# A change to a kernel

A Trainium2 kernel in raw Bass. Each change is traced through the code before it is run; then its result is given, and at the end why.

## The inputs

From the reference program:

~~~python
D_MODEL = 1024
BATCH = 1
SEQ = 256
DEPTH = 2
HEAD_DIM = 64
ATTN_Q_HEADS = 8
ATTN_KV_HEADS = 2
ATTN_GROUP = ATTN_Q_HEADS // ATTN_KV_HEADS
ATTN_WIDTH = ATTN_Q_HEADS * HEAD_DIM
ATTN_KV_WIDTH = ATTN_KV_HEADS * HEAD_DIM
WINDOW = 128
ATTN_BLOCK = 128
RWKV_HEADS = 8
RWKV_WIDTH = RWKV_HEADS * HEAD_DIM
DECAY_LORA = 64
ICLR_LORA = 64
GATE_LORA = 128
RWKV_SIZES = (RWKV_WIDTH, RWKV_WIDTH, RWKV_WIDTH, DECAY_LORA, ICLR_LORA, GATE_LORA)
RWKV_COLS = sum(RWKV_SIZES)
RWKV_LN_EPS = 64e-5
RET_HEADS = 8
RET_WIDTH = RET_HEADS * HEAD_DIM
RET_CHUNK = 128
ROPE_BASE = 10000.0
N_BRANCH = 3
IN_SIZES = (ATTN_WIDTH, ATTN_KV_WIDTH, ATTN_KV_WIDTH, RWKV_COLS,
            RET_WIDTH, RET_WIDTH, RET_WIDTH, RET_WIDTH, N_BRANCH * D_MODEL)
IN_WIDTH = sum(IN_SIZES)
D_FF = -((-8 * D_MODEL) // (3 * 256)) * 256
NORM_EPS = 1e-6
DEPTH_2 = 1
MIX_WIDTH = D_MODEL
MLSTM_WIDTH = MIX_WIDTH // 2
MLSTM_HEADS = 4
MLSTM_HEAD_DIM = MLSTM_WIDTH // MLSTM_HEADS
MLSTM_CHUNK = 128
def setup_inputs(seed=0):
    out = dict(first_inputs(seed))
    for name, value in second_inputs(seed + 1).items():
        if name != "x":
            out[name + "_2"] = value
    return out
def setup_inputs(seed=0):
    import zlib
    import numpy as np
    out = dict(_drawn_inputs(seed))
    spreads = {}
    factors = {'attn_q_norm_g': 8.0,
     'attn_k_norm_g': 8.0,
     'attn_sinks': 29.424,
     'rwkv_w2': 8.0,
     'rwkv_k_k': 7.343,
     'rwkv_k_a': 4.51,
     'rwkv_lnx_g': 4.644,
     'rwkv_lnx_b': 4.991,
     'b_ada_2': 2.696,
     'g_mix_2': 5.49,
     'conv_qk_b_2': 34.292,
     'mlstm_norm_g_2': 8.0,
     'conv_hy_b_2': 3.012,
     'hy_freq_2': 5.851,
     'hyena_norm_g_2': 8.0,
     'g_ffn_2': 5.645,
     'g_final_2': 8.007}
    for name, (base, spread) in spreads.items():
        noise = np.random.default_rng([zlib.crc32(name.encode()), seed]).standard_normal(out[name].shape)
        drawn = base * np.exp(spread * noise) if base else spread * noise
        out[name] = jnp.asarray(drawn.astype(out[name].dtype))
    for name, factor in factors.items():
        out[name] = (out[name] * factor).astype(out[name].dtype)
    return out
~~~

## The kernel

This version passes the check below. Parts that the changes do not touch are left out, as marked.

~~~python
import math
from contextlib import ExitStack
import numpy as np
import concourse.bass as bass
import concourse.mybir as mybir
from concourse.alu_op_type import AluOpType as ALU
F32 = mybir.dt.float32
U32 = mybir.dt.uint32
F32R = mybir.dt.float32r
ACT = mybir.ActivationFunctionType
AX = mybir.AxisListType.X
P = 128
T = 256
TT = T // P
D = 1024
KD = D // P
# ... lines 17 to 20 left out
F_FF = 2816
FB = F_FF // P
# ... lines 23 to 29 left out
B_AK, B_AV, B_R, B_K, B_V, B_LORA, B_GD, B_AQ, B_RQ, B_RK, B_RV, B_RG, B_GATE = (
# ... lines 31 to 35 left out
RING, SLOT = 3, 4096
RING_E = 6
LAYER_SLOTS, TWO_SLOTS, EXPERT_SLOTS = 45, 12, 12
START, TWO_BLOCKS = RING, 20
N_PROJ, N_ADA, N_MIX, N_OUT, N_FFN, N_DOWN = 30, 6, 12, 4, 22, 8
# ... lines 41 to 43 left out
Q_OUT = N_PROJ + N_ADA + 1 + N_MIX
Q_FFN = Q_OUT + N_OUT
Q_DOWN = Q_FFN + N_FFN
LAYER_BLOCKS = Q_DOWN + N_DOWN
S_ADA, S_MIX, S_OUT, S_FFN, S_DOWN = [15, 16, 17, 18, 20, 21], [19, 22, 23], 24, 26, 37
# ... lines 49 to 51 left out
for _s, _q in list(zip(S_ADA, Q_ADA)) + [(_s, _q[-1]) for _s, _q in zip(S_MIX, Q_MIX)]:
    SLOT_DONE[_s] = _q + 1
for _n in range(N_OUT // 2):
    SLOT_DONE[S_OUT + _n] = Q_OUT + 2 * _n + 2
for _n in range(N_FFN // 2):
    SLOT_DONE[S_FFN + _n] = Q_FFN + 2 * _n + 2
# ... lines 58 to 64 stand in the diff
BASE_LEVEL, LEVELS = 5, 7
BLOCK = 1 << BASE_LEVEL
GROUPS = 2 * TT
SPLIT_A = 8
SPLIT = list(range(SPLIT_A)) + list(range(S_OUT, LAYER_SLOTS))
C_ID, C_ONES, C_BD, C_PERM, C_DUP, C_COS, C_SIN = 0, 128, 256, 384, 512, 768, 1024
C_LVL = 1280
# ... lines 72 to 77 left out
PL_G1, PL_G2, PL_QN, PL_KN, PL_MU, PL_W0, PL_A0, PL_KK, PL_KA, PL_RK, PL_LG, PL_LB, PL_SINK = (
# ... lines 79 to 89 left out
def layer_constants():
# ... lines 91 to 104 left out
    for n in range(BASE_LEVEL, LEVELS):
        m = 1 << n
        at = C_LVL + (n - BASE_LEVEL) * P
        c[:, at:at + P] = (p // (2 * m) == f // (2 * m)) & (p // m % 2 == 0) & (f // m % 2 == 1)
# ... lines 109 to 165 left out
def build(nc, io):
    ctx = ExitStack()
    with ctx:
# ... lines 169 to 173 left out
        def rounded(name, within, column, shape):
            return nc.alloc_sbuf_tensor_at(name, [P] + shape, F32R, offset=place[within] + 4 * column)
        def sem(name):
            return ctx.enter_context(nc.semaphore(name))
        ring = sb("ring", [P, RING, SLOT])
        xT = sb("xT", [P, KD, T])
        hT = sb("hT", [P, KD, T])
# ... lines 181 to 183 left out
        proj = sb("proj", [P, 60, T])
        work = sb("work", [P, 16640])
# ... lines 186 to 193 left out
        PS = ctx.enter_context(nc.psum_tensor("PS", [P, 8, 512], F32))
        def w_(at, *dims):
# ... lines 196 to 198 left out
            v = work[:, at:at + n]
# ... lines 200 to 206 left out
        def banks(at, n, *dims):
            v = PS[:, at:at + n, :].rearrange("p a b -> p (a b)")
            if dims:
                m = 1
                for d in dims:
                    m *= d
                v = v[:, 0:m]
            if len(dims) == 2:
                v = v.rearrange("p (a b) -> p a b", b=dims[1])
            if len(dims) == 3:
                v = v.rearrange("p (a b c) -> p a b c", b=dims[1], c=dims[2])
            return v
# ... lines 219 to 229 left out
        GT, Y = w_(7168, HB, T), w_(8192, HB, T)
# ... lines 231 to 240 left out
        VRET, XR = w_(13312, TT, 512), w_(14336, HB, T)
        SQ, STD, RSTD = w_(5120, KD, T), w_(0, T), w_(256, T)
        HID = proj[:, 0:FB, :]
        SILU = proj[:, 24:28, :].rearrange("p a b -> p (a b)").rearrange("p (a b) -> p a b", b=512)
        high_0 = rounded("high_0", "work", 512, [SLOT])
        XU_H, XU_L = rounded("xu_h", "tri", 0, [KD, T]), rounded("xu_l", "tri", KD * T, [KD, T])
# ... lines 247 to 254 stand in the diff
            if n == 0:
                return high_0
            tile, first = (high_a, 0) if n < S_OUT else (high_f, S_OUT)
            return tile[:, (n - first) % 2, :]
        mod_rows = w_(15360, 512)
        MOD2 = mod[:, :].rearrange("p (l b n) -> p l n b", l=LAYERS, n=4)
        ring_full = [sem(f"ring_full{n}") for n in range(RING_E)]
        block_done = sem("block_done")
# ... lines 263 to 268 left out
        act_taken, dve_taken, silu_ready = sem("act_taken"), sem("dve_taken"), sem("silu_ready")
        high_ready, low_dve, low_pool, vec_order = sem("high_ready"), sem("low_dve"), sem("low_pool"), sem("vec_order")
# ... lines 271 to 278 left out
         rhs_ready, rhs_out, u_ready, u_out, y_ready, y_out, s_ready, st_ready, ln_in, ln_ss, ln_std, ln_rs, ln_wide, ob_ready,
         att_sq, att_ss, att_std, att_rs, att_wide, att_qk, att_tr, att_kv, sc_ready, sc_max, sc_exp, p_ready, pt_ready, pt_out, oa_ready, oa_out,
         rot_ready, rot_out, vr_ready, vr_out, dec_loaded, rs_ready, rs_out, oc_psum, oc_out, oc_sq, oc_ss, oc_std, oc_rs, oc_wide, oc_ready) = (L[n] for n in names)
        layer_sems = range(z_ready.num, oc_ready.num + 1)
        assert sorted(s.num for s in L.values()) == list(layer_sems)
        def done(l, q):
# ... lines 285 to 290 stand in the diff
            m = 1 << lev
            if len(x.shape) == 2:
                return x.rearrange("p (a s m) -> p a s m", s=2, m=m)[:, :, odd, :]
            return x.rearrange("p u (a s m) -> p u a s m", s=2, m=m)[:, :, :, odd, :]
        def hrow(h):
            return slice(HD * (h % 2), HD * (h % 2) + HD)
# ... lines 297 to 319 left out
        tok_high, tok_low = rounded("tok_high", "proj", 0, [TT, D]), rounded("tok_low", "proj", 49 * T, [TT, D])
        XS = proj[:, 8:24, :].rearrange("p e (k s) -> p e k s", s=CAP)
        XSE = proj[:, 24, :].rearrange("p (k s) -> p k s", s=CAP)
        PICK = rounded("pick", "proj", 25 * T, [TT, 512])
# ... lines 324 to 337 left out
        more_slots = w_(0, RING_E - RING, SLOT)
        def expert_slot(n):
            n %= RING_E
            return ring[:, n, :] if n < RING else more_slots[:, n - RING, :]
        def expert_full(e, n):
            base = FULLE if n % RING_E < RING else 0
# ... lines 344 to 352 left out
        S = {n: again[i - 1] if 0 < i <= len(again) else sem(n) for i, n in enumerate(names2)}
# ... lines 354 to 360 left out
        BASE2 = START + LAYERS * LAYER_BLOCKS
        FULL2 = 32 * LAYERS * LAYER_SLOTS // RING
        FULLE = FULL2 + 32 * TWO_SLOTS // RING
        IN2_ORDER = [(0, 512), (512, 512), (2048, 16), (1024, 512), (2064, 512), (2576, 512), (3088, 512), (1536, 512)]
        IN2_BLOCKS = [0, 4, None, 8, 16, 20, 24, 12]
        def second_sync(sp, load, by_rows):
            for n in range(TWO_SLOTS):
                if n < RING:
                    sp.wait_ge(block_done, BASE2 - (RING - 1 - n))
                else:
                    m = n - RING + 1
                    sp.wait_ge(block_done, BASE2 + (2 * m if m <= 8 else 16 + m - 8))
                s = n % RING
                if n < 8:
                    at, cols = IN2_ORDER[n]
                    by_rows(io["w_in_2"][0][:, at:at + cols], s, cols)
                else:
                    by_rows(io["w_out_2"][0][:, 256 * (n - 8):256 * (n - 7)], s, 256)
            sp.wait_ge(block_done, BASE2 + TWO_BLOCKS)
# ... lines 380 to 392 left out
            sp.dma_start(io["yT"].rearrange("(k p) t -> p k t", p=P), hT[:, :, :]).then_inc(out_done, 16)
# ... lines 394 to 396 left out
        def second_tensor(pe):
# ... lines 398 to 404 left out
            def four_columns(bank, src, signal):
                for b in range(4):
                    for t in range(TT):
                        c = TT * b + t
                        mm = nt.matmul(PS[:, bank, c:c + 1], src[:, b, P * t:P * (t + 1)], ones[:, 0:1], start=True, stop=True)
                mm.then_inc(signal, 1)
            def four_rows(bank, n):
                pe.wait_ge(r_rs, n)
                for b in range(4):
                    for t in range(TT):
                        c, at = TT * b + t, T * (b % 2) + P * t
                        mm = nt.transpose(PS[:, bank + b // 2, at:at + P], G_STAT[:, c:c + 1].broadcast_to([P, P]), ident)
                mm.then_inc(r_wide, 1)
            def product(q, weight, moving, kn, n_blocks=2, m=P, hyena_at=None):
# ... lines 419 to 428 left out
                mm.then_inc(block_done, 1)
            def project(lo, hi):
                for q in range(lo, hi):
                    n, half = q // 2, q % 2
                    s, cols = n % RING, IN2_ORDER[n][1]
                    if half == 0:
                        pe.wait_ge(ring_full[s], FULL2 + 32 * (n // RING + 1))
# ... lines 436 to 470 left out
            def mlstm():
# ... lines 472 to 479 left out
                for d in range(2):
                    for t in range(TT):
                        at = 4 * (2 * d + t)
# ... lines 483 to 537 left out
            def out():
                pe.wait_ge(cat_ready, 1)
                for n in range(4):
                    s = (8 + n) % RING
                    pe.wait_ge(ring_full[s], FULL2 + 32 * ((8 + n) // RING + 1))
# ... lines 543 to 626 left out
        def second_scalar(act):
# ... lines 628 to 642 left out
            def proj_out(lo, hi):
                for q in range(lo, hi):
                    act.wait_ge(block_done, BASE2 + q + 1)
                    at = IN2_BLOCKS[q // 2]
# ... lines 647 to 662 left out
            def filter_spectra(lo, hi):
                for i in range(lo, hi):
                    o, s, kt = i // 4, i // 2 % 2, i % 2
                    act.wait_ge(kf_ready, i + 1)
                    na.activation(KF[:, kt, o, s, :], PS[:, 4 + i % 4, :], ACT.Copy).then_inc(kf_out, 1)
# ... lines 668 to 681 left out
            na.activation(QK2, QK2, ACT.Silu).then_inc(conv_act, 1)
# ... lines 683 to 687 left out
            for t in range(TT):
                na.activation(VT2[:, t, :], PS[:, 6 + t, :], ACT.Copy).then_inc(m_out, 1)
            proj_out(8, 9)
            act.wait_ge(m_tr, 2)
            na.activation(small[:, 0:16], PS[:, 5, 0:16], ACT.Copy).then_inc(m_out, 1)
            act.wait_ge(rows_ready, 2)
            na.activation(EMR[0:H2], EMR[0:H2], ACT.Exp, scale=-1.0).then_inc(em_rows, 1)
            for h in range(H2):
                act.wait_ge(m_em, h + 1)
                na.activation(EMS.rearrange("p a b -> p (a b)"), PS[:, 4, :], ACT.Copy).then_inc(m_emo, 1)
# ... lines 698 to 700 left out
            for o in range(2):
                act.wait_ge(z_tr, o + 1)
                for t in range(TT):
                    na.activation(ZTOK[:, t, :], PS[:, 6 + t, :], ACT.Copy).then_inc(z_out, 1)
# ... lines 705 to 708 left out
            for i in range(4):
                t, g = i // 2, i % 2
                act.wait_ge(tok2, i + 1)
                na.activation(tok_high[:, t, 512 * g:512 * (g + 1)], PS[:, 4 + i, :], ACT.Copy).then_inc(tok2_out, 1)
# ... lines 713 to 715 left out
            na.activation(IG.rearrange("p a b -> p (a b)"), PS[:, 2, 0:32], ACT.Copy).then_inc(ix_out, 1)
            for k in range(KD):
                act.wait_ge(xs_psum, k + 1)
                na.activation(XS[:, :, k, :], banks(4 + k % 4, 1, EXPERTS, CAP), ACT.Copy).then_inc(xs_out, 1)
            with act.Fori(0, EXPERTS) as e:
                act.wait_ge(expert_slots, EXPERT_SLOTS * e + EXPERT_SLOTS + 4)
                na.activation(HSE, PS[:, 2, :], ACT.Silu).then_inc(hs_ready, 1)
                act.wait_ge(ht_ready, e + 1)
                na.activation(HTE, PS[:, 4, :], ACT.Copy).then_inc(ht_out, 1)
            root(3)
        def second_vector(dve):
            nv = nc.vector
            count = [0]
            def link(ins):
                count[0] += 1
                ins.then_inc(vec2, 1)
                dve.wait_ge(vec2, count[0])
# ... lines 733 to 738 left out
            def norm(n, gain, shift):
                root(n)
                for k in range(KD):
                    ins = nv.scalar_tensor_tensor(hT[:, k, :], xT[:, k, :], gain[:, k:k + 1], RSTD2, ALU.mult, ALU.mult)
                link(ins)
                for k in range(KD):
                    ins = nv.tensor_scalar(hT[:, k, :], hT[:, k, :], mod[:, shift + k:shift + k + 1], None, ALU.add)
                ins.then_inc(h2_ready, 1)
# ... lines 747 to 944 left out
            for n in range(4):
                dve.wait_ge(block_done, BASE2 + 16 + n + 1)
# ... lines 947 to 963 left out
        def _(sp):
# ... lines 965 to 974 left out
            for l in range(LAYERS):
                for n in range(LAYER_SLOTS):
                    if n >= RING:
                        sp.wait_ge(block_done, START + LAYER_BLOCKS * l + SLOT_DONE[n - RING])
                    else:
                        sp.wait_ge(block_done, START + LAYER_BLOCKS * l - (RING - 1 - n))
# ... lines 981 to 1002 left out
        def _(pool):
# ... lines 1004 to 1006 left out
            def low_parts(l, lo, hi):
                for j in range(lo, hi):
                    n = SPLIT[j]
                    c = slice(width(n) // 2, width(n))
                    w = ring[:, n % RING, c]
                    pool.wait_ge(high_ready, len(SPLIT) * l + j + 1)
                    pool.tensor_tensor(ring_low[:, n % RING, c], w, high(n)[:, c].bitcast(F32), ALU.subtract).then_inc(low_pool, 1)
            for l in range(LAYERS):
# ... lines 1015 to 1017 left out
                pool.wait_ge(block_done, done(l, UNSCALED - 1))
# ... lines 1019 to 1025 left out
                for n, at in enumerate((B_RQ, B_RK)):
                    x = proj[:, at:at + HB, :]
# ... lines 1028 to 1035 left out
                low_parts(l, SPLIT_A + 2, len(SPLIT))
            second_pool(pool)
        @block.tensor
        def _(pe):
            nt = nc.tensor
            def taken(l, q):
                if q >= 2:
                    pe.wait_ge(act_taken if BY_ACT[q - 2] else dve_taken, taken_at(l, q - 2))
                elif l:
                    pe.wait_ge(dve_taken, taken_at(l - 1, LAYER_BLOCKS + q - 2))
            def ada(l, n):
                q, s = Q_ADA[n], S_ADA[n] % RING
                pe.wait_ge(ring_full[s], full(l, S_ADA[n]))
                taken(l, q)
                for k in range(KD):
                    j = 32 * (k % 4)
                    mm = nt.matmul(PS[j:j + 32, bank(l, q), :], cond[:, k, 32 - n:64 - n], ring[:, s, 512 * k:512 * (k + 1)],
                                   start=(k < 4), stop=(k >= 4))
                mm.then_inc(block_done, 1)
            def ada_columns(l):
                taken(l, Q_COLS)
                pe.wait_ge(dve_taken, taken_at(l, Q_ADA[-1]))
                for b in range(4):
                    mm = nt.matmul(PS[:, bank(l, Q_COLS), N_ADA * b:N_ADA * (b + 1)], mod_rows[:, P * b:P * (b + 1)], con[:, C_SEL:C_SEL + N_ADA],
                                   start=True, stop=True)
                mm.then_inc(block_done, 1)
            def product(l, q, weight, moving, kn, n_blocks=2):
                taken(l, q)
                for b in range(n_blocks):
                    for k in range(kn):
                        mm = nt.matmul(PS[:, bank(l, q), T * b:T * (b + 1)], weight(b, k), moving(k), start=(k == 0), stop=(k == kn - 1))
                mm.then_inc(block_done, 1)
            def first_product(l, i, q, n, weight):
                j = SPLIT.index(n)
                m = 2 * l + i
                h, w = high(n), ring_low[:, n % RING, :]
                pe.wait_ge(high_ready, len(SPLIT) * l + j + 1)
                taken(l, q)
                early = 4 if m else 0
                norm_sums(m, 0, early)
                for b in range(2):
                    out = PS[:, bank(l, q), T * b:T * (b + 1)]
                    for k in range(KD):
                        if b == 0:
                            pe.wait_ge(xu_high, KD * m + k + 1)
                        c = weight(b, k)
# ... lines 1082 to 1087 left out
                    for k in range(KD):
                        c = weight(b, k)
                        nt.matmul(out, h[:, c:c + P], XU_L[:, k, :], start=False, stop=False)
                    if b == 0:
                        pe.wait_ge(low_dve, len(SPLIT) * l + j + 1)
                        if j:
                            pe.wait_ge(low_pool, (len(SPLIT) - 1) * l + j)
                    for k in range(KD):
                        c = weight(b, k)
                        mm = nt.matmul(out, w[:, c:c + P], XU_H[:, k, :], start=False, stop=(k == KD - 1))
                mm.then_inc(block_done, 1)
            def split_product(l, q, n, weight, high_x, low_x, kn, n_blocks=2, low_at=None, last_at=None):
                j = SPLIT.index(n)
                pe.wait_ge(low_dve, len(SPLIT) * l + j + 1)
                if j:
                    pe.wait_ge(low_pool, (len(SPLIT) - 1) * l + j)
                taken(l, q)
                h, w = high(n), ring_low[:, n % RING, :]
                for b in range(n_blocks):
                    out = PS[:, bank(l, q), T * b:T * (b + 1)]
                    for k in range(kn):
                        c = weight(b, k)
                        if last_at is not None and k in (0, kn - 4):
                            pe.wait_ge(dve_taken, taken_at(l, q - 3 if k == 0 else q - 1))
                        if last_at is not None and k == kn - 2:
                            pe.wait_ge(h_ready, last_at)
                        nt.matmul(out, h[:, c:c + P], high_x[:, k, :], start=(k == 0), stop=False)
                        nt.matmul(out, w[:, c:c + P], high_x[:, k, :], start=False, stop=False)
                    if b == 0 and low_at is not None:
                        pe.wait_ge(h_ready, low_at)
                    for k in range(kn):
# ... lines 1119 to 1124 stand in the diff
                        pe.wait_ge(sq_ready, 4 * m + k // 2 + 1)
                    mm = nt.matmul(PS[:, 2, 0:T], ones, SQ[:, k, :], start=(k == 0), stop=(k == KD - 1))
                if hi == KD:
                    mm.then_inc(ss_ready, 1)
            def project(l, lo, hi):
                for q in range(lo, hi):
                    s, half = q // 2 % RING, q % 2
                    if half == 0:
                        pe.wait_ge(ring_full[s], full(l, q // 2))
                    product(l, q, lambda b, k: ring[:, s, 512 * k + P * (2 * half + b):512 * k + P * (2 * half + b + 1)],
                            lambda k: hT[:, k, :], KD)
            def split_project(l, lo, hi):
                for q in range(lo, hi):
# ... lines 1138 to 1140 left out
                    elif q < UNSCALED:
                        split_product(l, q, q // 2, w, XU_H, XU_L, KD)
                    else:
                        if q == UNSCALED:
                            pe.wait_ge(h_ready, 7 * l + 1)
                        split_product(l, q, q // 2, w, XH_A, XL_A, KD, low_at=7 * l + 2 if q == UNSCALED else None)
            def head_columns(bank, src, blocks, signal):
                for b in range(blocks):
                    for t in range(TT):
                        c = 2 * (TT * b + t)
                        mm = nt.matmul(PS[:, bank, c:c + 2], src[:, b, P * t:P * (t + 1)], bd[:, 0:P:HD], start=True, stop=True)
                mm.then_inc(signal, 1)
            def head_rows(bank, wide, blocks, signal):
                for b in range(blocks):
                    for t in range(TT):
                        at = T * (b % 2) + P * t
                        mm = nt.transpose(PS[:, bank + b // 2, at:at + P], wide[:, b, P * t:P * (t + 1)], ident)
                mm.then_inc(signal, 1)
            def head_sums(bank, src, signal):
                for n in range(2):
                    mm = nt.matmul(PS[:, bank + n, :], bd, src[:, 2 * n:2 * n + 2, :].rearrange("p a b -> p (a b)"), start=True, stop=True)
# ... lines 1162 to 1231 left out
            def rwkv_levels(l):
                pe.wait_ge(q0_ready, GROUPS)
                pe.wait_ge(gram_taken, HEADS)
                for lev in range(BASE_LEVEL, LEVELS):
                    last = lev == LEVELS - 1
                    for pair in range(0, GROUPS, 2):
                        for g in (pair, pair + 1):
# ... lines 1239 to 1292 left out
            def attention(l):
# ... lines 1294 to 1311 left out
                for r, (t, heads) in enumerate(ROUNDS):
# ... lines 1313 to 1315 left out
                    for n, h in enumerate(heads):
                        at = n * w
                        mm = nt.matmul(PS[:, 2 + at // 512, at % 512:at % 512 + w], proj[hrow(h), B_AQ + h // 2, P * t:P * (t + 1)],
# ... lines 1319 to 1333 left out
            def rwkv_norm_and_retention(l):
                def rotate(n, at):
                    for b in range(2):
                        mm = nt.matmul(PS[:, 2 + 2 * n + b, :], perm, proj[:, at + 2 * b:at + 2 * b + 2, :].rearrange("p a b -> p (a b)"),
# ... lines 1338 to 1374 left out
            def mix(l, br, lo, hi):
                src, at, ready = ((proj, B_AQ, oa_out), (Y, 0, ob_ready), (proj, B_RQ, oc_ready))[br]
                s = S_MIX[br] % RING
                if lo == 0:
                    pe.wait_ge(ready, 3 if br == 0 else 1)
                    pe.wait_ge(ring_full[s], full(l, S_MIX[br]))
                for i in range(lo, hi):
                    product(l, Q_MIX[br][i], lambda b, k: ring[:, s, D * k + P * (2 * i + b):D * k + P * (2 * i + b + 1)],
                            lambda k: src[:, at + k, :], HB)
            def out(l):
# ... lines 1385 to 1391 stand in the diff
                        q, w = Q_FFN + 2 * n + g, lambda b, k: 2048 * g + 256 * k + P * b
                        if n + g == 0:
                            first_product(l, 1, q, S_FFN, w)
                        elif n == 0:
                            split_product(l, q, S_FFN, w, XU_H, XU_L, KD)
# ... lines 1397 to 1406 stand in the diff
                if l:
                    pe.wait_ge(layer_go, l)
                pe.wait_ge(const_loaded, 2 * 16)
                pe.wait_ge(lora_loaded, 16 * (l + 1))
                lora_products()
                split_project(l, 11, 12)
# ... lines 1413 to 1435 left out
            pe.wait_ge(dve_taken, taken_at(LAYERS - 1, LAYER_BLOCKS - 1))
# ... lines 1437 to 1439 left out
        def _(act):
            na = nc.scalar
            def proj_out(l, lo, hi):
                for q in range(lo, hi):
                    act.wait_ge(block_done, done(l, q))
                    f = ACT.Copy
                    if 2 * q >= B_GATE:
                        f = ACT.Sigmoid
                    elif 2 * q >= B_RG:
                        f = ACT.Silu
                    na.activation(proj[:, 2 * q:2 * q + 2, :].rearrange("p a b -> p (a b)"), PS[:, bank(l, q), :], f).then_inc(act_taken, 1)
            def high_weights(l, *slots):
                for n in slots:
                    act.wait_ge(ring_full[n % RING], full(l, n))
                    if n in (1, 2):
                        act.wait_ge(block_done, done(l, -1))
                    elif n - 2 in SPLIT:
                        act.wait_ge(block_done, done(l, SLOT_DONE[n - 2] - 1))
                    w = slice(0, width(n))
                    na.activation(high(n)[:, w], ring[:, n % RING, w], ACT.Copy).then_inc(high_ready, 1)
# ... lines 1460 to 1466 left out
            def lora_outputs():
# ... lines 1468 to 1473 left out
                for n in range(2):
                    na.activation(GT[:, 2 * n:2 * n + 2, :].rearrange("p a b -> p (a b)"), PS[:, 6 + n, :], ACT.Copy).then_inc(lora_out, 1)
            def rwkv_prep():
# ... lines 1477 to 1479 left out
                for t in range(TT):
                    na.activation(VTOK[:, t, :], PS[:, 4 + t, :], ACT.Copy).then_inc(tok_out, 1)
# ... lines 1482 to 1488 left out
            def rwkv_decayed():
                act.wait_ge(tok_ready, 2)
                for n in range(2):
                    na.activation(BKT[:, n, :], PS[:, 6 + n, :], ACT.Copy).then_inc(tok_out, 1)
            def rwkv_blocks_transposed(t):
                act.wait_ge(tq_ready, t + 1)
                for n in range(2):
                    g = 2 * t + n
                    na.activation(Q0[:, 4 * g:4 * g + 4, :].rearrange("p a b -> p (a b)"), PS[:, 6 + n, :], ACT.Copy).then_inc(q0_ready, 1)
            def rwkv_chunk(t):
                act.wait_ge(rhs_ready, t + 1)
                for odd in range(2):
                    na.activation(RHS[:, odd::2, :], banks(6 + odd, 1, HB, HD), ACT.Copy).then_inc(rhs_out, 1)
                act.wait_ge(u_ready, t + 1)
                na.activation(U[:, :, :].rearrange("p a b -> p (a b)"), PS[:, 2, :], ACT.Copy).then_inc(u_out, 1)
                act.wait_ge(y_ready, t + 1)
                na.activation(Y[:, :, P * t:P * (t + 1)], banks(3, 1, HB, P), ACT.Copy).then_inc(y_out, 1)
            def rwkv_norm():
# ... lines 1507 to 1509 left out
                for t in range(TT):
                    na.activation(VRET[:, t, :], PS[:, 6 + t, :], ACT.Copy).then_inc(vr_out, 1)
                act.wait_ge(ln_ss, 2)
                na.activation(LN_STAT, PS[:, 6, 0:4 * HB], ACT.Sqrt, bias=lnxc, scale=1.0 / HD).then_inc(ln_std, 1)
            def attention(l):
# ... lines 1515 to 1517 left out
                na.activation(VATT[:, :, :].rearrange("p a b -> p (a b)"), PS[:, 6, 0:T], ACT.Copy).then_inc(att_kv, 1)
                proj_out(l, 20, 22)
                act.wait_ge(att_tr, 2)
                na.activation(KDUP[:, :, :].rearrange("p a b -> p (a b)"), PS[:, 5, :], ACT.Copy).then_inc(att_kv, 1)
                for r, (t, heads) in enumerate(ROUNDS):
# ... lines 1523 to 1527 left out
                    na.activation(PT[:, :, :].rearrange("p a b -> p (a b)"), banks(6, 2), ACT.Copy).then_inc(pt_out, 1)
# ... lines 1529 to 1531 left out
                    na.activation(proj[:, B_AQ + b0:B_AQ + b1, P * t:P * (t + 1)],
                                  PS[:, 4, P * b0:P * b1].rearrange("p (a b) -> p a b", b=P), ACT.Copy).then_inc(oa_out, 1)
            def retention():
                act.wait_ge(oc_psum, 1)
                na.activation(proj[:, B_RQ:B_RQ + HB, :].rearrange("p a b -> p (a b)"), banks(6, 2), ACT.Copy).then_inc(oc_out, 1)
                act.wait_ge(oc_ss, 1)
# ... lines 1538 to 1551 stand in the diff
                        act.dma_start(par[:, :], io["layer_params"][l + 1]).then_inc(par_loaded, 16)
                        act.dma_start(lora[:, :], io["layer_lora"][l + 1]).then_inc(lora_loaded, 16)
                high_weights(l, *range(S_DOWN + 2, LAYER_SLOTS))
            act.dma_start(xT[:, :, :], io["xT"]).then_inc(x_loaded, 16)
            act.dma_start(par[:, :], io["layer_params"][0]).then_inc(par_loaded, 16)
            act.dma_start(lora[:, :], io["layer_lora"][0]).then_inc(lora_loaded, 16)
# ... lines 1558 to 1561 left out
            na.activation(bias[:, 3:4], bias[:, 2:3], ACT.Copy)
            high_weights(0, 0)
            for l in range(LAYERS):
# ... lines 1565 to 1567 left out
                proj_out(l, UNSCALED, 4)
# ... lines 1569 to 1597 left out
                act.wait_ge(block_done, done(l, Q_MIX[1][-1]))
                act.wait_ge(oc_ready, 1)
                act.sem_inc(layer_fin, 1)
                high_weights(l, S_OUT, S_OUT + 1, S_FFN, S_FFN + 1)
# ... lines 1602 to 1605 left out
            act.wait_ge(dve_taken, taken_at(LAYERS - 1, LAYER_BLOCKS - 1))
# ... lines 1607 to 1609 left out
        def _(dve):
            nv = nc.vector
            count = [0]
            def link(ins):
                count[0] += 1
                ins.then_inc(vec_order, 1)
                dve.wait_ge(vec_order, count[0])
            def low_weights(l, n):
                c = slice(0, width(n) // 2 if n else width(n))
                w = ring[:, n % RING, c]
                dve.wait_ge(high_ready, len(SPLIT) * l + SPLIT.index(n) + 1)
                nv.tensor_tensor(ring_low[:, n % RING, c], w, high(n)[:, c].bitcast(F32), ALU.subtract).then_inc(low_dve, 1)
# ... lines 1622 to 1627 left out
            def low_part(low, x, h):
                return nv.tensor_tensor(low, x, h.bitcast(F32), ALU.subtract)
# ... lines 1630 to 1642 left out
            rstd_wide = RSTD.unsqueeze(1).broadcast_to([P, 2, T])
            def norm(gain, high_x, low_x, ready, between):
                for k in range(KD):
                    ins = nv.scalar_tensor_tensor(hT[:, k, :], xT[:, k, :], par[:, gain + k:gain + k + 1], RSTD, ALU.mult, ALU.mult)
                link(ins)
                high_part(high_x[:, :, :], hT[:, :, :]).then_inc(h_ready, 1)
                if between is not None:
                    scaled_tile(*between)
                dve.wait_ge(h_ready, ready)
                low_part(low_x[:, :, :], hT[:, :, :], high_x[:, :, :]).then_inc(h_ready, 1)
            def scaled_tile(l, q):
                dve.wait_ge(block_done, done(l, q))
                nv.tensor_tensor(proj[:, 2 * q:2 * q + 2, :], banks(bank(l, q), 1, 2, T), rstd_wide, ALU.mult).then_inc(dve_taken, 1)
            def token_shift(l, at, blocks):
                q = (at + blocks - 1) // 2
                dve.wait_ge(dve_taken, taken_at(l, UNSCALED - 1))
                if BY_ACT[q]:
                    dve.wait_ge(act_taken, taken_at(l, q))
                raw, shift = proj[:, at:at + blocks, :], SHIFT[:, at - B_R:at - B_R + blocks, :]
                nv.tensor_tensor(shift[:, :, 1:T], raw[:, :, 0:T - 1], raw[:, :, 1:T], ALU.subtract)
                link(nv.tensor_scalar(shift[:, :, 0:1], raw[:, :, 0:1], -1.0, None, ALU.mult))
                for b in range(blocks):
                    ins = nv.scalar_tensor_tensor(raw[:, b, :], shift[:, b, :], par[:, PL_MU + at - B_R + b:PL_MU + at - B_R + b + 1],
# ... lines 1666 to 1710 left out
            def rwkv_triangles(t):
# ... lines 1712 to 1714 left out
                for n in range(2):
                    nv.copy_predicated(LM[:, HEADS * t + 4 * n:HEADS * t + 4 * n + 4, :], mask, banks(4 + 2 * t + n, 1, 4, P)).then_inc(l_taken, 1)
# ... lines 1717 to 1750 left out
            def ada_rows(l, n):
                dve.wait_ge(block_done, done(l, Q_ADA[n]))
                rows = PS[:, bank(l, Q_ADA[n]), :]
                if n == 0:
                    nv.tensor_copy(mod_rows[:, :], rows).then_inc(dve_taken, 1)
                else:
                    dve.wait_ge(dve_taken, taken_at(l, Q_ADA[n] - 1))
                    nv.tensor_tensor(mod_rows[:, :], rows, mod_rows[:, :], ALU.add).then_inc(dve_taken, 1)
            def ada_columns(l):
                dve.wait_ge(block_done, done(l, Q_COLS))
                m = MOD2[:, l, :, :]
                nv.tensor_tensor(m, PS[:, bank(l, Q_COLS), 0:4 * N_ADA].rearrange("p (n b) -> p n b", b=N_ADA), m, ALU.add).then_inc(dve_taken, 1)
            def rwkv_levels(l):
                for lev in range(BASE_LEVEL, LEVELS):
                    at = C_LVL + P * (lev - BASE_LEVEL)
                    lm = con[:, at:at + P].unsqueeze(1).broadcast_to([P, 4, P])
                    for pair in range(0, GROUPS, 2):
                        for g in (pair, pair + 1):
                            dve.wait_ge(w1_ready, GROUPS * (lev - BASE_LEVEL) + g + 1)
                            nv.tensor_tensor(W1S[:, 4 * (g % 2):4 * (g % 2) + 4, :], banks(6 + g % 2, 1, 4, P), lm, ALU.mult).then_inc(w1_masked, 1)
# ... lines 1771 to 1778 left out
            def rwkv_chunk(l, t):
# ... lines 1780 to 1787 left out
                if t == 0:
                    dve.wait_ge(s_ready, 1)
                    nv.tensor_tensor(ST, banks(5, 1, HB, HD), SC.unsqueeze(2).broadcast_to([P, HB, HD]), ALU.mult).then_inc(st_ready, 1)
            def attention(l):
                q, kk = proj[:, B_AQ:B_AQ + HB, :], proj[:, B_AK, :]
                dve.wait_ge(act_taken, taken_at(l, 9))
                dve.wait_ge(block_done, done(l, 2 * SPLIT_A - 1))
# ... lines 1795 to 1797 left out
                nv.tensor_tensor(r, banks(2, 2, HB, T), v, ALU.mult).then_inc(bonus_out, 1)
# ... lines 1799 to 1813 left out
                nv.scalar_tensor_tensor(q, q, par[:, PL_QN:PL_QN + 1], banks(2, 2, HB, T), ALU.mult, ALU.mult).then_inc(att_qk, 1)
                nv.scalar_tensor_tensor(kk, kk, par[:, PL_KN:PL_KN + 1], PS[:, 4, 0:T], ALU.mult, ALU.mult).then_inc(att_qk, 1)
                solve(0, 8)
                at = 0
                for rnd, (t, heads) in enumerate(ROUNDS):
# ... lines 1819 to 1822 left out
                    sink = par[:, PL_SINK + at:PL_SINK + at + n]
                    at += n
# ... lines 1825 to 1827 left out
                    link(nv.scalar_tensor_tensor(s, banks(2, 2, n, w), HD ** -0.5, mask.unsqueeze(1).broadcast_to([P, n, w]), ALU.mult, ALU.add))
# ... lines 1829 to 1843 left out
            def rwkv_norm_and_retention(l):
                dve.wait_ge(ln_ss, 1)
                dve.wait_ge(y_out, 2)
                link(nv.scalar_tensor_tensor(Y, banks(4, 2, HB, T), -1.0 / HD, Y, ALU.mult, ALU.add))
                nv.tensor_tensor(X1, Y, Y, ALU.mult).then_inc(ln_in, 1)
                sin = con[:, C_SIN:C_SIN + T].unsqueeze(1).broadcast_to([P, HB, T])
                dve.wait_ge(act_taken, taken_at(l, 17))
                for n, at in enumerate((B_RQ, B_RK)):
                    x = proj[:, at:at + HB, :]
# ... lines 1853 to 1857 left out
                    link(nv.tensor_tensor(XR, banks(2 + 2 * n, 2, HB, T), sin, ALU.mult))
# ... lines 1859 to 1867 left out
                link(nv.tensor_tensor(Y, banks(0, 2, HB, T), Y, ALU.mult))
# ... lines 1869 to 1880 left out
                nv.tensor_tensor(o, GATED, banks(2, 2, HB, T), ALU.mult).then_inc(oc_ready, 1)
                mix(l, 1, 3, 4)
            def mix(l, br, lo, hi):
                for i in range(lo, hi):
                    q = Q_MIX[br][i]
                    gate = proj[:, B_GATE + KD * br + 2 * i:B_GATE + KD * br + 2 * i + 2, :]
                    out = hT[:, 2 * i:2 * i + 2, :]
                    dve.wait_ge(block_done, done(l, q))
                    ps = banks(bank(l, q), 1, 2, T)
                    if br == 0:
                        nv.tensor_tensor(out, ps, gate, ALU.mult).then_inc(dve_taken, 1)
                    else:
                        link(nv.tensor_tensor(gate, ps, gate, ALU.mult))
                        if i == 0:
                            dve.wait_ge(dve_taken, taken_at(l, q - 1))
                        nv.tensor_tensor(out, out, gate, ALU.add).then_inc(dve_taken, 1)
                    if br == 2:
# ... lines 1898 to 1904 stand in the diff
                            low_weights(l, S_OUT + i // 3)
            def residual(l, q0, n, blocks, next_slots, m, gain):
# ... lines 1907 to 1913 stand in the diff
                            unscaled_high(k, gain)
                        if blocks == 2 or i % 2:
                            square(blocks * i // 2)
                        for k in range(blocks * i, blocks * (i + 1)):
                            unscaled_low(m, k, gain)
                    if i in next_slots:
                        low_weights(*next_slots[i])
            def ffn(l):
# ... lines 1922 to 1937 stand in the diff
                        dve.wait_ge(h_ready, 7 * l + 6)
                    else:
                        link(ins)
                    ins = low_part(HID_low[:, 2 * n:2 * n + 2, :], x, h)
                    if n == N_FFN // 2 - 1:
                        ins.then_inc(h_ready, 1)
                    low_weights(l, S_FFN + 2 + n)
# ... lines 1945 to 1956 left out
            for l in range(LAYERS):
# ... lines 1958 to 1960 left out
                norm(PL_G1, XH_A, XL_A, 7 * l + 1, (l, 1))
                for q in range(2, UNSCALED):
# ... lines 1963 to 1977 left out
                rwkv_norm_and_retention(l)
                dve.sem_inc(layer_fin, 1)
                mix(l, 2, 0, 4)
                residual(l, Q_OUT, N_OUT, 2, {1: (l, S_FFN)}, 2 * l + 1, PL_G2)
                low_weights(l, S_FFN + 1)
                norm_scale(2 * l + 1)
# ... lines 1984 to 1990 stand in the diff
                after = {i: (l, S_DOWN + 2 + i) for i in range(N_DOWN - 2)}
                if l + 1 < LAYERS:
                    after[N_DOWN - 2] = (l + 1, 0)
                residual(l, Q_DOWN, N_DOWN, 1, after, 2 * (l + 1), PL_G1 if l + 1 < LAYERS else None)
            dve.wait_ge(dve_taken, taken_at(LAYERS - 1, LAYER_BLOCKS - 1))
            dve.wait_ge(layer_go, LAYERS)
# ... lines 1997 to 1999 left out
def kernel(**inputs):
# ... lines 2001 to 2004 left out
    blocks = lambda m: np.ascontiguousarray(m.reshape(KD, P, -1).transpose(1, 0, 2))
    one_more = lambda layers: np.stack(layers + [np.zeros_like(layers[0])])
    arrays["xT"] = blocks(a["x"][0].T)
# ... lines 2008 to 2011 left out
    arrays["router"] = blocks(a["w_router_2"][0])
# ... lines 2013 to 2026 left out
~~~

## The check

Each version is built for the chip and then run in the instruction-level simulator with its race detector on. The run must end, and the outputs must be finite and agree with the reference within bounds. A version can fail by a data race, a semaphore race, a deadlock, NaN or inf, wrong values, a read of memory that it has not written, or a refusal by the build. The simulator fills memory that was never written with NaN and refuses most reads of bytes that still belong to an earlier tile. The race detector takes semaphore waits and drains, with what follows from them, as order. Queue order serves between TensorE's matmuls and transposes, except in the row-tile case below; on another engine it does not order a compute instruction's write after an earlier compute instruction's read, whatever the distance. It also counts as data races, when nothing orders them, two engines on one PSUM bank and 32-partition quadrant, reads included; two matmuls from different row tiles of one tiling mode into one bank and quadrant; and two Pool instructions in which different Q7 cores both read or both write the same 16 partitions, the cores being counted from each operand's start partition. A wait on an engine's compute instruction covers its earlier compute instructions. Most reads of SBUF or PSUM bytes last written under another tensor's name are refused, padding included.

## Change 1, to the kernel above

~~~diff
--- before.py
+++ after.py
@@ -58,7 +58,8 @@
 for _n in range(N_DOWN):
     SLOT_DONE[S_DOWN + _n] = Q_DOWN + _n + 1
 UNSCALED = 3
-BY_ACT = [UNSCALED <= q < N_PROJ or (Q_FFN < q < Q_DOWN and (q - Q_FFN) % 2 == 0) for q in range(LAYER_BLOCKS)]
+BY_ACT = [UNSCALED <= q < N_PROJ for q in range(LAYER_BLOCKS)]
+WIDE = [Q_OUT <= q < Q_FFN or Q_FFN + 3 <= q < Q_DOWN or q > Q_DOWN for q in range(LAYER_BLOCKS)]
 def taken_at(l, q):
     per_layer = sum(b == BY_ACT[q] for b in BY_ACT)
     return per_layer * l + sum(b == BY_ACT[q] for b in BY_ACT[:q + 1])
@@ -247,8 +248,10 @@
         high_a, high_f = rounded("high_a", "proj", 28 * T, [2, SLOT]), rounded("high_f", "work", 8192, [2, SLOT])
         ring_low = rounded("ring_low", "ring", 0, [RING, SLOT])
         XH_A, XL_A = rounded("xh_a", "work", 9216, [KD, T]), rounded("xl_a", "work", 11264, [KD, T])
-        XH_F, hT_low = rounded("xh_f", "work", 3072, [KD, T]), rounded("hT_low", "hT", 0, [KD, T])
-        HID_H, HID_low = rounded("hid_h", "proj", 28 * T, [FB, T]), rounded("hid_low", "proj", 0, [FB, T])
+        XF = rounded("xf", "work", 1024, [2, KD, T])
+        XH_F, XL_F = XF[:, 0, :, :], XF[:, 1, :, :]
+        HIDS = rounded("hids", "proj", 0, [2, 28, T])
+        HID_low, HID_H = HIDS[:, 0, 0:FB, :], HIDS[:, 1, 0:FB, :]
         def width(n):
             return FB * P if n >= S_DOWN else SLOT
         def high(n):
@@ -285,6 +288,12 @@
             return START + LAYER_BLOCKS * l + q + 1
         def bank(l, q):
             return (LAYER_BLOCKS * l + q) % 2
+        def silu_at(l, n, step):
+            per = [[g and WIDE[Q_FFN + 2 * g], True, g > 0] for g in range(N_FFN // 2)]
+            return sum(map(sum, per)) * l + sum(map(sum, per[:n])) + sum(per[n][:step + 1])
+        def halves(l, q, n):
+            v = PS[:, 4 + 2 * bank(l, q):4 + 2 * bank(l, q) + n, :]
+            return v[:, :, 0:T], v[:, :, T:2 * T]
         def full(l, n):
             return 32 * (LAYER_SLOTS // RING * l + n // RING + 1)
         def every_other(x, lev, odd):
@@ -1119,6 +1128,27 @@
                         c = weight(b, k)
                         mm = nt.matmul(out, h[:, c:c + P], low_x[:, k, :], start=False, stop=(k == kn - 1))
                 mm.then_inc(block_done, 1)
+            def wide_product(l, q, n, weight, pair, high_x, kn, n_blocks=2):
+                j = SPLIT.index(n)
+                pe.wait_ge(high_ready, len(SPLIT) * l + j + 1)
+                taken(l, q)
+                h, w = high(n), ring_low[:, n % RING, :]
+                at = 0 if high_x is XH_F else T
+                for b in range(n_blocks):
+                    both = PS[:, 4 + 2 * bank(l, q) + b, :]
+                    for k in range(kn - 1):
+                        c = weight(b, k)
+                        nt.matmul(both.rearrange("p (a t) -> p a t", t=T), h[:, c:c + P], pair[:, :, k, :], start=(k == 0), stop=False)
+                    if b == 0:
+                        pe.wait_ge(low_dve, len(SPLIT) * l + j + 1)
+                        if j:
+                            pe.wait_ge(low_pool, (len(SPLIT) - 1) * l + j)
+                    for k in range(kn):
+                        c = weight(b, k)
+                        nt.matmul(both[:, at:at + T], w[:, c:c + P], high_x[:, k, :], start=False, stop=False)
+                    c = weight(b, kn - 1)
+                    mm = nt.matmul(both.rearrange("p (a t) -> p a t", t=T), h[:, c:c + P], pair[:, :, kn - 1, :], start=False, stop=True)
+                mm.then_inc(block_done, 1)
             def norm_sums(m, lo, hi):
                 for k in range(lo, hi):
                     if k % 2 == 0:
@@ -1385,7 +1415,7 @@
                 pe.wait_ge(h_ready, 7 * l + 3)
                 for n in range(2):
                     for i in range(2):
-                        split_product(l, Q_OUT + 2 * n + i, S_OUT + n, lambda b, k: 512 * k + P * (2 * i + b), XH_F, hT_low, KD)
+                        wide_product(l, Q_OUT + 2 * n + i, S_OUT + n, lambda b, k: 512 * k + P * (2 * i + b), XF, XH_F, KD)
             def ffn(l):
                 for n in range(N_FFN // 2):
                     for g in range(2):
@@ -1397,10 +1427,12 @@
                         else:
                             if n == 1 and g == 0:
                                 pe.wait_ge(h_ready, 7 * l + 4)
-                            split_product(l, q, S_FFN + n, w, XH_F, hT_low, KD, low_at=7 * l + 5 if n == 1 and g == 0 else None)
-                for n in range(N_DOWN):
-                    split_product(l, Q_DOWN + n, S_DOWN + n, lambda b, k: P * k, HID_H, HID_low, FB, 1,
-                                  last_at=7 * l + 6 if n == 0 else None, low_at=7 * l + 7 if n == 0 else None)
+                                split_product(l, q, S_FFN + n, w, XH_F, XL_F, KD, low_at=7 * l + 5)
+                            else:
+                                wide_product(l, q, S_FFN + n, w, XF, XH_F, KD)
+                split_product(l, Q_DOWN, S_DOWN, lambda b, k: P * k, HID_H, HID_low, FB, 1, last_at=7 * l + 6, low_at=7 * l + 7)
+                for n in range(1, N_DOWN):
+                    wide_product(l, Q_DOWN + n, S_DOWN + n, lambda b, k: P * k, HIDS, HID_H, FB, 1)
             pe.sem_inc(block_done, START)
             for l in range(LAYERS):
                 split_project(l, 0, 11)
@@ -1538,14 +1570,15 @@
                 na.activation(OC_STAT, PS[:, 2, 0:4 * HB], ACT.Sqrt, bias=epsc, scale=1.0 / HD).then_inc(oc_std, 1)
             def ffn(l):
                 for n in range(N_FFN // 2):
-                    if n == 0:
-                        act.wait_ge(dve_taken, taken_at(l, Q_FFN))
-                        na.activation(SILU[:, 0, :], SILU[:, 0, :], ACT.Silu).then_inc(silu_ready, 1)
-                    else:
+                    silu = SILU[:, n % 2, :]
+                    if WIDE[Q_FFN + 2 * n]:
                         act.wait_ge(block_done, done(l, Q_FFN + 2 * n))
-                        if n >= 2:
-                            act.wait_ge(dve_taken, taken_at(l, Q_FFN + 2 * n - 3))
-                        na.activation(SILU[:, n % 2, :], PS[:, bank(l, Q_FFN), :], ACT.Silu).then_inc(act_taken, 1)
+                        na.activation(silu.rearrange("p (a b) -> p a b", b=T), halves(l, Q_FFN + 2 * n, 2)[0], ACT.Copy).then_inc(silu_ready, 1)
+                    act.wait_ge(dve_taken, taken_at(l, Q_FFN + 2 * n))
+                    na.activation(silu, silu, ACT.Silu).then_inc(silu_ready, 1)
+                    if n:
+                        act.wait_ge(block_done, done(l, Q_FFN + 2 * n + 1))
+                        na.activation(HID[:, 2 * n:2 * n + 2, :], halves(l, Q_FFN + 2 * n + 1, 2)[0], ACT.Copy).then_inc(silu_ready, 1)
                     high_weights(l, S_FFN + 2 + n)
                     if n == 1 and l + 1 < LAYERS:
                         act.wait_ge(h_ready, 7 * l + 4)
@@ -1898,7 +1931,7 @@
                         dve.wait_ge(dve_taken, taken_at(l, q))
                         h = XH_F[:, 2 * i:2 * i + 2, :]
                         link(high_part(h, out))
-                        ins = low_part(hT_low[:, 2 * i:2 * i + 2, :], out, h)
+                        ins = low_part(XL_F[:, 2 * i:2 * i + 2, :], out, h)
                         if i == 3:
                             ins.then_inc(h_ready, 1)
                         if i in (0, 3):
@@ -1907,7 +1940,12 @@
                 for i in range(n):
                     dve.wait_ge(block_done, done(l, q0 + i))
                     x = xT[:, blocks * i:blocks * (i + 1), :]
-                    nv.tensor_tensor(x, x, banks(bank(l, q0 + i), 1, blocks, T), ALU.add).then_inc(dve_taken, 1)
+                    if WIDE[q0 + i]:
+                        first, second = halves(l, q0 + i, blocks)
+                        link(nv.tensor_tensor(x, x, first, ALU.add))
+                        nv.tensor_tensor(x, x, second, ALU.add).then_inc(dve_taken, 1)
+                    else:
+                        nv.tensor_tensor(x, x, banks(bank(l, q0 + i), 1, blocks, T), ALU.add).then_inc(dve_taken, 1)
                     dve.wait_ge(dve_taken, taken_at(l, q0 + i))
                     if gain is not None:
                         for k in range(blocks * i, blocks * (i + 1)):
@@ -1922,16 +1960,23 @@
                 for n in range(N_FFN // 2):
                     x, h = HID[:, 2 * n:2 * n + 2, :], HID_H[:, 2 * n:2 * n + 2, :]
                     silu = SILU[:, n % 2, :].rearrange("p (a b) -> p a b", b=T)
-                    dve.wait_ge(block_done, done(l, Q_FFN + 2 * n + 1))
-                    if n == 0:
-                        nv.tensor_tensor(x, banks(bank(l, Q_FFN + 1), 1, 2, T), rstd_wide, ALU.mult).then_inc(dve_taken, 1)
-                        dve.wait_ge(dve_taken, taken_at(l, Q_FFN + 1))
-                        dve.wait_ge(silu_ready, l + 1)
-                        link(nv.tensor_tensor(x, x, silu, ALU.mult))
+                    gate, up = Q_FFN + 2 * n, Q_FFN + 2 * n + 1
+                    if n:
+                        dve.wait_ge(block_done, done(l, gate))
+                        if WIDE[gate]:
+                            dve.wait_ge(silu_ready, silu_at(l, n, 0))
+                            nv.tensor_tensor(silu, silu, halves(l, gate, 2)[1], ALU.add).then_inc(dve_taken, 1)
+                        else:
+                            nv.tensor_copy(silu, banks(bank(l, gate), 1, 2, T)).then_inc(dve_taken, 1)
+                    dve.wait_ge(block_done, done(l, up))
+                    if n:
+                        dve.wait_ge(silu_ready, silu_at(l, n, 2))
+                        nv.tensor_tensor(x, x, halves(l, up, 2)[1], ALU.add).then_inc(dve_taken, 1)
                     else:
-                        dve.wait_ge(act_taken, taken_at(l, Q_FFN + 2 * n))
-                        nv.tensor_tensor(x, banks(bank(l, Q_FFN + 1), 1, 2, T), silu, ALU.mult).then_inc(dve_taken, 1)
-                        dve.wait_ge(dve_taken, taken_at(l, Q_FFN + 2 * n + 1))
+                        nv.tensor_tensor(x, banks(bank(l, up), 1, 2, T), rstd_wide, ALU.mult).then_inc(dve_taken, 1)
+                    dve.wait_ge(dve_taken, taken_at(l, up))
+                    dve.wait_ge(silu_ready, silu_at(l, n, 1))
+                    link(nv.tensor_tensor(x, x, silu, ALU.mult))
                     ins = high_part(h, x)
                     if n == N_FFN // 2 - 1:
                         ins.then_inc(h_ready, 1)
@@ -1984,7 +2029,7 @@
                 dve.wait_ge(block_done, done(l, Q_FFN))
                 nv.tensor_tensor(SILU[:, 0, :].rearrange("p (a b) -> p a b", b=T), banks(bank(l, Q_FFN), 1, 2, T), rstd_wide, ALU.mult)\
                     .then_inc(dve_taken, 1)
-                norm(PL_G2, XH_F, hT_low, 7 * l + 4, None)
+                norm(PL_G2, XH_F, XL_F, 7 * l + 4, None)
                 ffn(l)
                 if l + 1 < LAYERS:
                     dve.wait_ge(par_loaded, 16 * (l + 2))
~~~

### Trace

1. Hunks in order.
   - `BY_ACT` loses its FFN entries; `WIDE` is new.
   - `XF` takes work columns 1024 to 5119; `HIDS` takes proj blocks 0 to 55.
   - `silu_at` and `halves` are new (`silu_ready` values, PS banks 4 to 7).
   - `wide_product` is new on TensorE.
   - `out(l)` and `ffn(l)` on PE call it, with `split_product` kept for gate 1 and Q_DOWN.
   - ACT `ffn` copies first halves and increments `silu_ready`.
   - The mix writes `XL_F` instead of `hT_low`.
   - `residual` adds two halves.
   - DVE `ffn` takes gates and ups.
   - `norm` writes `XL_F`.

2. Indices. LAYER_BLOCKS = 30+6+1+12+4+22+8 = 83, so Q_OUT = 49, Q_FFN = 53, Q_DOWN = 75. `WIDE` is true for 49 to 52, 56 to 74 and 76 to 82. Narrow blocks are 53, 54, 55 and 75. PE uses `wide_product` for four outs, for up 1 (56), for n = 2 to 10 (57 to 74) and for Q_DOWN+1 to +7. The two sets are equal.

3. Are the wide operands legal? The output is `PS[:, 4 + 2 * bank(l, q) + b, :]`, 512 fp32, one 2 KiB bank. The moving operand `pair[:, :, k, :]` is [128, 2, 256], 512 columns, partitions from dim 0. Both fit the one-bank limit in the Trainium skill's "PSUM — Partial Sum Buffer".

4. Is the sum right? For XF the halves are (high, low) and `at` is 0: columns 0 to 255 get h·XH plus w·XH, columns 256 to 511 get h·XL. `XH_F` is passed as the same object, so `is` holds. For HIDS block 0 is low and block 1 is high; `at` is T, giving h·low first and h·high + w·high second. The first matmul with start covers all 512 columns, so later partial writes find the bits set and add. The final k = kn-1 matmul covers both halves. All three split terms are present once per k.

5. Is a weight read too early? `wide_product` waits `high_ready` before `h`, then `low_dve` and, for j > 0, `low_pool` before the first `w`. `ring_low` lies on the ring's own bytes, but only the w matmuls read it. Block b = 1 follows those waits. Reloads still wait for SLOT_DONE, whose block numbers are unchanged.

6. Banks 4 to 7 at the first out product: the earlier readers there include retention's ACT copy `banks(6, 2)` and DVE's `banks(4, 2)`. Mix 2 waited for `oc_ready`, and `out` waits for `h_ready` 7l+3, which follows them. Banks 0 to 3 are not touched. Reuse: `taken(l, q)` waits for q-2, with the same parity. Q_FFN+3 = 56 waits for 54, and the last wide user of its banks, 52, was taken before 54 was issued. Down 76 waits for 74 and 77 for 75, with 73 taken before. At the layer end, q = 0 and 1 wait for 81 and 82 of the previous layer, before the LoRA products write high banks.

7. `silu_ready` counts. ACT makes 1 increment at n = 0, 2 at n = 1 and 3 for n = 2 to 10: 30 a layer. `per` gives [0, True, False], [False, True, True] and [True, True, True]; the `g and` at 0 yields 0, so 30 again. At l = 0, n = 2: `silu_at` step 0 is 3+1 = 4, step 1 is 5, step 2 is 6. ACT's order is gate copy (4), silu (5), up copy (6). At n = 10: 28, 29, 30. Only ACT increments it, so no ambiguity appears.

8. `dve_taken` counts: the FFN blocks are now all on DVE, and its order is Q_FFN before `norm`, then up 0, gate 1, up 1 and on, matching `taken_at`. ACT's FFN increments of `act_taken` are gone together with their BY_ACT entries.

9. Can ACT and DVE meet on one bank? Gate n ≥ 2: ACT reads half 0 and increments; DVE waits `silu_at(l, n, 0)`, then reads half 1. Up n ≥ 1: DVE waits step 2 first. Gate 1 is narrow: DVE alone reads it. PE reuse waits for `dve_taken`, which follows ACT's read through `silu_ready`. Every reading pair is ordered.

10. Is SILU overwritten while still read? ACT at n = 2 writes slot 0, last read by DVE's product at n = 0. That product is linked, so it finished before gate 1's DVE copy was issued; ACT waited for that copy's `dve_taken`. The middle n = 5 against n = 3 and the last n = 10 against n = 8 follow likewise. The Silu in place waits for `dve_taken` of the gate.

11. HID: ACT writes blocks 2n and 2n+1 after `block_done` of up n; the earlier mix readers are done, since `out` waited for DVE's last mix. DVE adds in place, waits its own `dve_taken`, multiplies with a link, and makes high then low with the link between. SILU blocks 24 to 27 and the upper HIDS at 28 to 49 are disjoint from HID 0 to 21.

12. Names: `HID_low` and `HID_H` are views of `hids`, so `HIDS` reads bytes written as `hids`. Unwritten rows 22 to 27 of either half are never indexed (k < 22). `XF` reads bytes written through its own views, both by the mix and by `norm`.

13. Q_DOWN stays split: k = 0 to 17 wait for up 9, which follows the linked high part of n = 8; k = 18 waits for up 10; k = 20 waits for 7l+6; lows wait for 7l+7. Wide downs come after it.

14. XF placement: columns 1024 to 3071 are new for FFN data. RSTD ends at 511, SQ starts at 5120 and high_f at 8192. `high_0` covers 512 to 4607, so nothing lives there across layers; its next write waits for the ring load of slot 0, itself waiting for down blocks, after all XF reads. Some work tiles inside the layer are in left-out lines; mix 2 writes only after `block_done` of its product, behind `oc_ready`. `norm` rewrites XF after `residual` has waited for all outs, and PE reads high at 7l+4 and low at 7l+5.

15. Could the new ACT waits close a cycle? ACT at n needs gate n, DVE's gate take and up n. PE's up n needs weights S_FFN+n, whose high was made at iteration n-2 and whose low halves DVE made at n-2 and Pool after that high copy, plus up n-1 taken. DVE's up n needs ACT's up copy, which precedes `high_weights(l, S_FFN + 2 + n)`. That call already needed up n done. Each edge points backwards.

16. Residual: `link` finishes the first add before the second; `dve_taken` is on the second and awaited. Each instruction has one PSUM input. With blocks = 1 the view is [128, 1, 256], as x is. The removed in-place overwrite of hT leaves no printed reader short.

17. No step ends in a fault. The riskiest new access is ACT's read of half 0 beside DVE's read of half 1 in one bank; `dve.wait_ge(silu_ready, silu_at(l, n, 2))` and its step 0 twin close it. A left-out work tile under columns 1024 to 3071 remains a small risk. The forecast is a pass.

Verdict before the run: it passes the check (chance of passing: 84 in 100).

### Result

The version passed the check. It also gave the right result on a Trainium2 chip.

## Why change 1 passed

A near version failed with a data race:

~~~text
RaceCondition: Single-core race (core 0)
READ(high_f_53) without proper synchronization with prior op WRITE(high_f_53) which is Activation instruction #145, but this READ is only synchronized with Activation instructions through #144.
Prior Instruction I-8233 : ACT Activation wait:S[block_done]>=78 out=[dt.float32r@high_f_53_set:[[8192, 128], [1, 2816]]] in=[dt.float32@ring_set+8192:[[12288, 128], [1, 2816]], 0, 1, 0] func=ActivationFunctionType.Copy  update:S[high_ready]++1
[cut]
~~~

From that version to this one:

~~~diff
--- before.py
+++ after.py
@@ -1131,4 +1131,5 @@
             def wide_product(l, q, n, weight, pair, high_x, kn, n_blocks=2):
                 j = SPLIT.index(n)
+                pe.wait_ge(high_ready, len(SPLIT) * l + j + 1)
                 taken(l, q)
                 h, w = high(n), ring_low[:, n % RING, :]
~~~

The place most easily broken is the first read of a split weight. `split_product` starts with `pe.wait_ge(low_dve, ...)`. `low_weights` waits for the same slot's `high_ready` before its increment, so that wait also covers the high copy. `wide_product` moves `low_dve` behind the `h` matmuls for k = 0 to kn-2, 21 of them in a down block. In block 76 only `pe.wait_ge(high_ready, len(SPLIT) * l + j + 1)` orders those reads.

The near version lacks exactly that line. Its message names the write of `high_f` from `ring_set+8192`, 2816 wide, after `block_done` >= 78. In layer 0 that is 3 + `SLOT_DONE[36]` = 3 + 75, so slot 38 (`S_DOWN` + 1, ring slot 2, `high_f` half 0). Its reader is likely the first `h` matmul of block 76. The missing wait there is 22 + 1 = 23.

Order reached only Activation #144, likely the HID copy of up 10, which ACT issues just before `high_weights(l, S_FFN + 2 + n)` at n = 10. Half 0 last held slot 36, so stale weights could be read. The rule comes from the message and the code: a read needs a wait that covers another engine's write.

The trace in hindsight. Step 5 decided it: "waits `high_ready` before `h`, then `low_dve`"; steps 9 and 10 closed the shared banks and SILU.

Step 11, "high then low with the link between", is false at n = 10: there `dve.wait_ge(h_ready, 7 * l + 6)` stands in place of the link.

Step 14, "nothing lives there across layers", is false: `high_0` of layer l+1 (512 to 4607) is written during layer l, since `after[N_DOWN - 2]` holds `(l + 1, 0)` and its low part waits for that copy. The load it needs waits until block 80 is done, after all XF reads.

Step 14 left open the unprinted work tiles under columns 1024 to 3071; the pass and the chip run show no fault from them.

To carry over. When a new matmul routine moves an existing wait behind its first products, check which other writes that wait covered at second hand, and that each operand read earlier still has a wait that covers its write.
